# A change to a kernel

A Trainium2 kernel in Tile for eight cores. Each change is traced through the code before it is run; then its result is given, and at the end why.

## The inputs

From the reference program:

~~~python
D_MODEL = 1024
BATCH = 1
SEQ = 2048
DEPTH = 1
CHUNK = 64
GROUP_W = 512
N_GROUPS = 3
D_MIX = N_GROUPS * GROUP_W
H_A = 4
DH_A = GROUP_W // H_A
CONV_K = 4
POOL_WINDOWS = (2, 4, 8, 16)
N_POOL = len(POOL_WINDOWS)
DC_B = GROUP_W // N_POOL
H_C = 4
DH_C = GROUP_W // H_C
N_MEM = 256
EPS = 1e-6
_SIZES = (2 * GROUP_W, GROUP_W, GROUP_W, GROUP_W, 2 * H_A, GROUP_W, GROUP_W, GROUP_W, GROUP_W)
N_IN = sum(_SIZES)
_OFFS = tuple(int(v) for v in np.cumsum(_SIZES)[:-1])
kernel_name = "hybrid_mlstm_pool_memattn_block"
_drawn_inputs = setup_float32
def setup_float32(seed: int = 0) -> dict:
    key = jax.random.key(0)
    ks = jax.random.split(key, 16)
    nrm = jax.random.normal
    f32 = jnp.float32
    x = nrm(ks[0], (BATCH, SEQ, D_MODEL), f32)
    mem = nrm(ks[1], (BATCH, N_MEM, D_MODEL), f32)
    norm_g = 1.0 + 0.1 * nrm(ks[2], (DEPTH, D_MODEL), f32)
    w_in = nrm(ks[3], (DEPTH, D_MODEL, N_IN), f32) * D_MODEL ** -0.5
    b_i = 0.1 * nrm(ks[4], (DEPTH, H_A), f32)
    b_f = jnp.linspace(3.0, 6.0, H_A, dtype=f32)[None, :] + 0.1 * nrm(ks[5], (DEPTH, H_A), f32)
    b_gates = jnp.concatenate([b_i, b_f], axis=-1)
    conv_w = nrm(ks[6], (DEPTH, CONV_K, 2 * GROUP_W), f32) * CONV_K ** -0.5
    conv_b = 0.02 * nrm(ks[7], (DEPTH, 2 * GROUP_W), f32)
    mlstm_norm_g = 1.0 + 0.1 * nrm(ks[8], (DEPTH, GROUP_W), f32)
    pool_w = nrm(ks[9], (DEPTH, N_POOL, DC_B, DC_B), f32) * DC_B ** -0.5
    pool_scale = 1.0 + 0.1 * nrm(ks[10], (DEPTH, GROUP_W), f32)
    mem_norm_g = 1.0 + 0.1 * nrm(ks[11], (DEPTH, D_MODEL), f32)
    w_mem_kv = nrm(ks[12], (DEPTH, D_MODEL, 2 * GROUP_W), f32) * D_MODEL ** -0.5
    w_out = nrm(ks[13], (DEPTH, D_MIX, D_MODEL), f32) * D_MIX ** -0.5
    final_norm_g = 1.0 + 0.1 * nrm(ks[14], (D_MODEL,), f32)
    return {"x": x, "mem": mem, "norm_g": norm_g, "w_in": w_in, "b_gates": b_gates,
            "conv_w": conv_w, "conv_b": conv_b, "mlstm_norm_g": mlstm_norm_g,
            "pool_w": pool_w, "pool_scale": pool_scale, "mem_norm_g": mem_norm_g,
            "w_mem_kv": w_mem_kv, "w_out": w_out, "final_norm_g": final_norm_g}
def setup_float32(seed=0):
    import zlib
    import numpy as np
    out = dict(_drawn_inputs(seed))
    spreads = {}
    factors = {'conv_b': 24.902, 'mem_norm_g': 8.0, 'mlstm_norm_g': 4.166, 'pool_scale': 4.37}
    for name, (base, spread) in spreads.items():
        noise = np.random.default_rng([zlib.crc32(name.encode()), seed]).standard_normal(out[name].shape)
        drawn = base * np.exp(spread * noise) if base else spread * noise
        out[name] = __import__('jax').numpy.asarray(drawn.astype(out[name].dtype))
    for name, factor in factors.items():
        out[name] = (out[name] * factor).astype(out[name].dtype)
    return out
def setup_inputs():
    return {k: jnp.asarray(v).astype(jnp.bfloat16) for k, v in setup_float32(0).items()}
~~~

## The kernel

This version passes the check below. Parts that the changes do not touch are left out, as marked.

~~~python
import numpy as np
import concourse.bass as bass
from concourse import mybir
from concourse.libnrt import (
    PhysicalAddress,
    get_dma_mask_from_physical,
    logical_to_physical_core_id,
)
BF = mybir.dt.bfloat16
F32 = mybir.dt.float32
ALU = mybir.AluOpType
ACT = mybir.ActivationFunctionType
AX = mybir.AxisListType
HALO = 16
NT = 256
NX = NT + HALO
NQ = NT + 3
EPS = 1e-6
QC = 0.25 / float(np.sqrt(128.0))
NEG = -1.0e30
O_Q, O_K, O_V, O_O, O_ZA, O_G, O_U, O_ZB, O_QC, O_ZC = 0, 512, 1024, 1536, 2048, 2560, 2568, 3080, 3592, 4104
WINS = (2, 4, 8, 16)
def input_shard_spec():
    return {"w_mem_kv": (None, None, ("core_a", "core_b", "hbm"))}
def rank_table():
    t = np.zeros((8, 128, 96), np.float32)
    for r in range(8):
# ... lines 28 to 33 left out
        for g, w in enumerate(WINS):
# ... lines 35 to 37 left out
def kernel(tc, ins, outs):
    nc = tc.nc
    out = outs[0]
    P = 128
    x2 = ins["x"][0]
    w_in = ins["w_in"][0].rearrange("(ko p) n -> p ko n", p=P)
    w_out = ins["w_out"][0].rearrange("(ko p) n -> p ko n", p=P)
    wkv_d = ins["w_mem_kv"][0].rearrange("(ko p) n -> p ko n", p=P)
    table = nc.inline_tensor(rank_table(), name="ranktab")
    spid = nc.sync.partition_id()
    apid = nc.scalar.partition_id()
    E = mybir.EngineType
    with (
        tc.sbuf_pool(name="cst", bufs=1) as cp,
        tc.sbuf_pool(name="wts", bufs=1) as wp,
        tc.sbuf_pool(name="wk", bufs=2) as wk,
        tc.psum_pool(name="pj", bufs=5) as pj,
        tc.psum_pool(name="tp", bufs=3) as tp,
        tc.tile_pool(name="dr", bufs=1, space=bass.MemoryType.DRAM) as dr,
# ... lines 57 to 68 stand in the diff
        x_h = x2.rearrange("(t p) d -> p t d", p=HALO)
        nc.sync.dma_start(out=xm[:, 0:1, :], in_=x_t[:, bass.ds(spid * 2, 1), :])
        nc.sync.dma_start(out=xm[:, 1:2, :], in_=x_t[:, bass.ds(spid * 2 + 1, 1), :])
        nc.sync.dma_start(out=xh[:], in_=x_h[:, bass.ds((spid * 16 + 127) % 128, 1), :])
# ... lines 73 to 79 stand in the diff
        def wload(name, lo, after=None):
            t = wp.tile([P, 8, 512], BF, name=name, tag="w", bufs=NW)
            d = nc.sync.dma_start(out=t[:], in_=w_in[:, :, lo : lo + 512])
            if after is not None:
                tc.add_manual_dep(d.ins, after.ins.name, mybir.DependencyInfo(mybir.DependencyClass.Sync, mybir.DependencyReason.DATA), reason="pace")
            return t
        NW = 5
        w_v = wload("w_v", O_V)
        w_k = wload("w_k", O_K)
        memt = cp.tile([P, 2, 1024], BF, name="memt", tag="memres")
        nc.sync.dma_start(out=memt[:], in_=ins["mem"][0].rearrange("(t p) d -> p t d", p=P))
# ... lines 91 to 105 stand in the diff
        nc.gpsimd.memset(v1[:, :, :, 128:129], 1.0)
        ones8 = cp.tile([4, 8], F32, name="ones8")
        nc.vector.memset(ones8[:], 1.0)
        phi = cp.tile([4, 9], F32, name="phi")
        nc.vector.memset(phi[:, 0:1], 0.0)
        fold = cp.tile([P, P], F32, name="fold")
        for i in range(2):
            nc.gpsimd.tensor_tensor(out=fold[:, 64 * i : 64 * i + 64], in0=idf[:, 0:64], in1=idf[:, 64:128], op=ALU.add)
        def rs_act(rs, ssq):
            nc.scalar.activation(out=rs, in_=ssq, func=ACT.Ln, scale=1.0 / 1024, bias=epst[0 : ssq.shape[0], :])
            nc.scalar.activation(out=rs, in_=rs, func=ACT.Exp, scale=-0.5)
        xT = cp.tile([P, 8, NX], BF, name="xT")
        ssx = cp.tile([P, 3], F32, name="ssx")
        rsx = cp.tile([P, 3], F32, name="rsx")
        junka = wk.tile([P, 1024], BF, name="junka", tag="junka", bufs=1)
        junkd = wk.tile([P, 1024], BF, name="junkd", tag="xsh", bufs=1)
        nc.scalar.activation(out=junka[:], in_=xm[:, 0, :], func=ACT.Square, accum_out=ssx[:, 0:1])
        rs_act(rsx[:, 0:1], ssx[:, 0:1])
        nc.vector.scalar_tensor_tensor(out=junkd[:], in0=xm[:, 1, :], scalar=1.0, in1=xm[:, 1, :], op0=ALU.mult, op1=ALU.mult, accum_out=ssx[:, 1:2])
        rs_act(rsx[:, 1:2], ssx[:, 1:2])
        nc.scalar.activation(out=junka[0:HALO, :], in_=xh[:], func=ACT.Square, accum_out=ssx[0:HALO, 2:3])
        rs_act(rsx[0:HALO, 2:3], ssx[0:HALO, 2:3])
# ... lines 128 to 138 stand in the diff
        xs1 = wk.tile([P, 1024], BF, name="xs", tag="xs", bufs=2)
        nc.vector.tensor_scalar(out=xs1[:], in0=xm[:, 1, :], scalar1=rsx[:, 1:2], scalar2=None, op0=ALU.mult)
        xsh = wk.tile([HALO, 1024], BF, name="xsh", tag="xsh", bufs=1)
        nc.vector.tensor_scalar(out=xsh[:], in0=xh[:], scalar1=rsx[0:HALO, 2:3], scalar2=rt[0:HALO, 0:1], op0=ALU.mult, op1=ALU.mult)
        def put_T(xs, np_, col):
            ps = tp.tile([P, 8, np_], BF, name="tpx", tag="tp")
            for k in range(8):
                nc.tensor.transpose(out=ps[:, k, :], in_=xs[0:np_, k * P : (k + 1) * P], identity=idb[0:np_, 0:np_])
            nd = 5 if np_ == P else 8
            nc.vector.tensor_tensor(out=xT[:, 0:nd, col : col + np_], in0=ps[:, 0:nd, :], in1=gcol[:, 0:nd].unsqueeze(2).to_broadcast([P, nd, np_]), op=ALU.mult)
            for k in range(nd, 8):
                nc.scalar.activation(out=xT[:, k, col : col + np_], in_=ps[:, k, :], func=ACT.Copy, scale=gcol[:, k : k + 1])
# ... lines 151 to 166 stand in the diff
                nc.tensor.matmul(ps[:, 0:n], lhsT=w[:, k, lo : lo + P], rhs=xT[:, k, NX - n :], start=(k == 0), stop=(k == 7))
            return ps
        def proj_R(w, t):
            ps = pj.tile([P, 512], F32, name="pjR", tag="pj")
            for k in range(8):
# ... lines 172 to 174 left out
        c_all = cp.tile([P, 8, 516], BF, name="c_all")
        kv_all = cp.tile([P, 8, 256], BF, name="kv_all")
        ev0 = cp.tile([P, 7, 1024], BF, name="ev0")
        ev1 = cp.tile([P, 7, 2, 512], BF, name="ev1")
        with tc.collective(
            replica_groups=[list(range(8))],
            shared_outs=[g_all[:], c_all[:], kv_all[:], ev0[:], ev1[:]],
            sems=3 + 21,
        ) as cc:
# ... lines 184 to 189 left out
            for k in range(8):
                nc.tensor.matmul(gp[0:36, 0:NT], lhsT=wg[:, k, :], rhs=xT[:, k, HALO:], start=(k == 0), stop=(k == 7))
            fa = cp.tile([64, NT], F32, name="fa", tag="faemr")
            fm_ = cp.tile([64, NT], F32, name="fm_")
            f_ = slice(32, 36)
            nc.scalar.activation(out=fa[f_, :], in_=gp[f_, 0:NT], func=ACT.Abs, bias=bg[f_, :])
# ... lines 196 to 201 stand in the diff
            nc.vector.scalar_tensor_tensor(out=ar[:], in0=gp[0:4, 0:NT], scalar=bg[0:4, :], in1=Fc[:], op0=ALU.add, op1=ALU.subtract)
            Am = cp.tile([4, NT], F32, name="Am")
            nc.vector.tensor_tensor_scan(out=Am[:], data0=ar[:], data1=ar[:], initial=NEG, op0=ALU.max, op1=ALU.max)
            gsend = cp.tile([4, 2], F32, name="gsend")
            nc.vector.tensor_copy(out=gsend[:, 0:1], in_=Fc[:, NT - 1 : NT])
            gs_i = nc.vector.tensor_copy(out=gsend[:, 1:2], in_=Am[:, NT - 1 : NT])
            nam = cp.tile([4, 1], F32, name="nam")
            nc.vector.tensor_scalar(out=nam[:], in0=Am[:, NT - 1 : NT], scalar1=-1.0, scalar2=None, op0=ALU.mult)
# ... lines 210 to 220 left out
            def conv_a(w, dst, h, blk):
                ps = proj_T(w, h * P, NQ)
                ac = wk.tile([P, NT], F32, name="cacc", tag="cacc", bufs=3)
                nc.scalar.activation(out=ac[:], in_=ps[:, 0:NT], func=ACT.Identity, scale=cols[:, C_CW + blk : C_CW + blk + 1], bias=cols[:, C_CB + blk : C_CB + blk + 1])
                for j in range(1, 4):
                    nc.vector.scalar_tensor_tensor(out=ac[:], in0=ps[:, j : j + NT], scalar=cols[:, C_CW + 8 * j + blk : C_CW + 8 * j + blk + 1], in1=ac[:], op0=ALU.mult, op1=ALU.add)
                pend.append((dst, h, blk, ac))
            def conv_t():
                dst, h, blk, ac = pend.pop(0)
                th = wk.tile([P, NT], F32, name="cth", tag="cth", bufs=3)
                nc.scalar.activation(out=th[:], in_=ac[:], func=ACT.Tanh, scale=(0.5 / QC if blk < 4 else 0.5))
                pend2.append((dst, h, th, ac))
            def conv_f():
                dst, h, th, ac = pend2.pop(0)
# ... lines 235 to 252 stand in the diff
            for t in range(2):
                xs = wk.tile([P, 1024], BF, name="xs", tag="xs", bufs=2)
                nc.gpsimd.tensor_scalar(out=xs[:], in0=memt[:, t, :], scalar1=mrs[:, t : t + 1], scalar2=None, op0=ALU.mult)
                mxs.append(xs)
            conv_a(w_k, kT, 3, 7)
            conv_t()
            conv_f()
            cps = tp.tile([P, 32], F32, name="cps", tag="tp")
            for t in range(2):
                nc.tensor.transpose(out=cps[:, t * 4 : t * 4 + 4], in_=ar[:, t * P : (t + 1) * P], identity=idf[0:4, 0:4])
                nc.tensor.transpose(out=cps[:, 8 + t * 4 : 12 + t * 4], in_=wr[:, t * P : (t + 1) * P], identity=idf[0:4, 0:4])
            acol = cp.tile([P, 2, 4], F32, name="acol")
            wcol = cp.tile([P, 2, 4], F32, name="wcol")
            nc.vector.tensor_copy(out=acol[:], in_=cps[:, 0:8].rearrange("p (t h) -> p t h", t=2))
            nc.vector.tensor_copy(out=wcol[:], in_=cps[:, 8:16].rearrange("p (t h) -> p t h", t=2))
            conv_t()
# ... lines 269 to 275 stand in the diff
                nc.scalar.activation(out=u[:], in_=ps[:, 0:NX], func=ACT.Copy)
                cur, lo, w = u, 0, 1
                while w < WINS[g]:
                    nxt = wk.tile([P, NX], F32, name=f"s{w}", tag=("sA" if w in (1, 4) else "sB"), bufs=1)
                    n = NX - lo - w
                    nc.gpsimd.tensor_tensor(out=nxt[:, lo + w : NX], in0=cur[:, lo + w : NX], in1=cur[:, lo : lo + n], op=ALU.add)
# ... lines 282 to 292 stand in the diff
                    nc.tensor.transpose(out=ps[:, k, :], in_=mxs[t][:, k * P : (k + 1) * P], identity=idb[:])
                nc.scalar.activation(out=memT[:, :, t * P : (t + 1) * P], in_=ps[:], func=ACT.Copy)
            kr = cp.tile([P, 2, 4, 128], BF, name="kr", tag="krqe")
            def kr_block(h):
                ps = tp.tile([P, 2, P], BF, name="tpk", tag="tp")
                for t in range(2):
                    nc.tensor.transpose(out=ps[:, t, :], in_=kT[:, h, t * P : (t + 1) * P], identity=idb[:])
                for t in range(2):
                    nc.vector.tensor_scalar(out=kr[:, t, h, :], in0=ps[:, t, :], scalar1=wcol[:, t, h : h + 1], scalar2=None, op0=ALU.mult)
            u_block(0)
            kr_block(0)
# ... lines 304 to 310 stand in the diff
            cl = cp.tile([P, 516], BF, name="cl")
            for h in range(4):
                ps = pj.tile([P, 512], F32, name="pjc", tag="pj")
                for t in range(2):
                    nc.tensor.matmul(ps[:, 0:129], lhsT=kr[:, t, h, :], rhs=v1[:, t, h, :], start=(t == 0), stop=(t == 1))
                nc.scalar.activation(out=cl[:, h * 129 : (h + 1) * 129], in_=ps[:, 0:129], func=ACT.Copy)
            mp = pj.tile([P, 512], F32, name="pjm", tag="pj")
            for k in range(8):
# ... lines 319 to 325 stand in the diff
            ps = tp.tile([P, NT], BF, name="tpm2", tag="tp")
            for t in range(2):
                nc.tensor.transpose(out=ps[:, t * P : (t + 1) * P], in_=tmpT[:, t * P : (t + 1) * P], identity=idb[:])
            tmpR = cp.tile([P, NT], BF, name="tmpR")
            nc.vector.tensor_scalar(out=tmpR[:], in0=ps[:], scalar1=rt[:, 18:19], scalar2=None, op0=ALU.mult)
            kvs = cp.tile([P, NT], BF, name="kvs")
            nc.vector.scalar_tensor_tensor(out=kvs[:], in0=tmpT[:], scalar=rt[:, 17:18], in1=tmpR[:], op0=ALU.mult, op1=ALU.add)
# ... lines 333 to 339 stand in the diff
            nc.vector.tensor_tensor(out=gsc[:], in0=gsc[:], in1=rt[0:4, 1:9], op=ALU.add)
            mgx = cp.tile([4, 1], F32, name="mgx")
            nc.vector.tensor_reduce(out=mgx[:], in_=gsc[:], op=ALU.max, axis=AX.X)
            nc.vector.tensor_scalar(out=mgx[:], in0=mgx[:], scalar1=0.0, scalar2=None, op0=ALU.max)
            ftm = cp.tile([4, 8], F32, name="ftm")
            mpv = cp.tile([4, 1], F32, name="mpv")
            nc.vector.tensor_tensor(out=ftm[:], in0=g_all[:, :, 0], in1=rt[0:4, 9:17], op=ALU.mult)
            nc.vector.tensor_reduce(out=mpv[:], in_=ftm[:], op=ALU.add, axis=AX.X)
            nc.vector.tensor_tensor(out=mpv[:], in0=mpv[:], in1=mgx[:], op=ALU.add)
# ... lines 349 to 351 left out
            nc.vector.tensor_scalar(out=rb[:, 0:NT], in0=Am[:], scalar1=mpv[:], scalar2=-1.0, op0=ALU.max, op1=ALU.mult)
            nc.vector.tensor_copy(out=rb[:, 256:257], in_=mpv[:])
            nc.vector.tensor_scalar(out=gsc[:], in0=gsc[:], scalar1=mgx[:], scalar2=None, op0=ALU.subtract)
            nc.scalar.activation(out=rb[:, 257:265], in_=gsc[:], func=ACT.Exp)
            emr = cp.tile([4, NT], F32, name="emr", tag="faemr")
            nc.vector.tensor_tensor(out=emr[:], in0=rb[:, 0:NT], in1=Fc[:], op=ALU.subtract)
            nc.scalar.activation(out=emr[:], in_=emr[:], func=ACT.Exp)
            rbd = dr.tile([4, RB], F32, name="rbd")
# ... lines 360 to 366 stand in the diff
                nc.scalar.activation(out=qcT[:, h, :], in_=ps[:, 0:NT], func=ACT.Copy, scale=float(128.0**-0.5))
            conv_a(w_q, qT, 0, 0)
            qc_block(0)
            conv_a(w_q, qT, 1, 1)
            conv_t()
# ... lines 372 to 384 left out
            nc.sync.dma_start(out=plw[:], in_=ins["pool_w"][0].rearrange("g c d -> c g d"))
            mg = cp.tile([P, 512], BF, name="mg")
            nc.sync.dma_start(out=mg[:], in_=ins["mlstm_norm_g"][0].partition_broadcast(P))
            w_za = wload("w_za", O_ZA)
            w_o = wload("w_o", O_O)
            gf = cp.tile([P, 1024], BF, name="gf")
            nc.sync.dma_start(out=gf[:], in_=ins["final_norm_g"][:].partition_broadcast(P))
# ... lines 392 to 394 left out
            for hf in range(2):
                hs = slice(64 * hf, 64 * hf + 64)
                nc.sync.dma_start(out=gf2[hs, :], in_=ins["final_norm_g"][hf * 512 : hf * 512 + 512].partition_broadcast(64))
                nc.sync.dma_start(out=x2t[hs, :, :], in_=x_q[:, bass.ds(spid * 4 + 2, 2), hf * 512 : hf * 512 + 512])
            wo = []
            for i in range(3):
                t = wp.tile([P, 4, 1024], BF, name=f"wo{i}", tag="w", bufs=NW)
                j = (i + 1) % 3
                nc.sync.dma_start(out=t[:], in_=w_out[:, 4 * j : 4 * j + 4, :])
                wo.append(t)
# ... lines 405 to 407 left out
            def w_block(h):
                nc.scalar.activation(out=WT[:, h, 0:256], in_=bc[:, h, 0:256], func=ACT.Exp, bias=acol[:, 0, h : h + 1])
                nc.scalar.activation(out=WT[:, h, 256:384], in_=bc[:, h, 128:256], func=ACT.Exp, bias=acol[:, 1, h : h + 1])
                for d in range(2):
                    blk = WT[:, h, 256 * d : 256 * d + 128]
                    nc.gpsimd.affine_select(out=blk, in_=blk, pattern=[[1, P]], compare_op=ALU.is_ge, fill=0.0, base=0, channel_multiplier=-1)
            def silu2(dst, ps, n):
                th = wk.tile([P, 512], F32, name="zth", tag="zth", bufs=2)
                nc.scalar.activation(out=th[:, 0:n], in_=ps[:, 0:n], func=ACT.Tanh, scale=0.5)
                nc.vector.scalar_tensor_tensor(out=dst, in0=th[:, 0:n], scalar=1.0, in1=ps[:, 0:n], op0=ALU.add, op1=ALU.mult)
            ycT = cp.tile([P, 4, NT], BF, name="ycT")
            pns, ptss = {}, {}
            def att_s(h):
# ... lines 421 to 427 stand in the diff
                for t in range(2):
                    nc.scalar.activation(out=pn[:, t, :], in_=sp[:, t * 256 : (t + 1) * 256], func=ACT.Exp, bias=nmx[:, t : t + 1], accum_out=sm[:, t : t + 1])
                pns[h] = (pn, sm)
            def att_n(h):
                pn, sm = pns[h]
                nc.vector.reciprocal(out=sm[:], in_=sm[:])
                for t in range(2):
                    nc.vector.tensor_scalar(out=pn[:, t, :], in0=pn[:, t, :], scalar1=sm[:, t : t + 1], scalar2=None, op0=ALU.mult)
            def att_t(h):
                pn, sm = pns[h]
                pt = tp.tile([P, 2, NT], BF, name="tpp", tag="tp")
                for t in range(2):
                    for m in range(2):
                        nc.tensor.transpose(out=pt[:, m, t * P : (t + 1) * P], in_=pn[:, t, m * P : (m + 1) * P], identity=idb[:])
                pts = wk.tile([P, 2, NT], BF, name="pts", tag="pts", bufs=3)
                if h % 2 == 0:
                    nc.vector.tensor_copy(out=pts[:], in_=pt[:])
                else:
                    nc.scalar.activation(out=pts[:], in_=pt[:], func=ACT.Copy)
                ptss[h] = pts
            def att_y(h):
                ps = pj.tile([P, 512], F32, name="pjy", tag="pj")
                for m in range(2):
                    nc.tensor.matmul(ps[:, 0:NT], lhsT=kv_all[:, 4 + h, m * P : (m + 1) * P], rhs=ptss[h][:, m, :], start=(m == 0), stop=(m == 1))
                nc.vector.scalar_tensor_tensor(out=ycT[:, h, :], in0=ps[:, 0:NT], scalar=0.5, in1=szc[:, h, :], op0=ALU.mult, op1=ALU.mult)
            szc = cp.tile([P, 4, NT], BF, name="szc")
            def zc_block(h):
                ps = proj_T(w_zc, h * P, NT)
                silu2(szc[:, h, :], ps, NT)
            ST = cp.tile([P, 4, 384], BF, name="ST")
            def s_block(h):
                ps = pj.tile([P, 512], F32, name="pjs", tag="pj")
                nc.tensor.matmul(ps[:, 0:256], lhsT=kT[:, h, 0:P], rhs=qT[:, h, :], start=True, stop=True)
                nc.tensor.matmul(ps[:, 256:384], lhsT=kT[:, h, P:NT], rhs=qT[:, h, P:NT], start=True, stop=True)
                nc.vector.tensor_tensor(out=ST[:, h, :], in0=ps[:, 0:384], in1=WT[:, h, :], op=ALU.mult)
            def qe_block(h):
                eb = wk.tile([P, NT], BF, name="eb", tag="eb")
                nc.scalar.activation(out=eb[:], in_=bc[:, h, 0:256], func=ACT.Exp, bias=bc[:, h, 256:257])
# ... lines 466 to 486 stand in the diff
                ps2 = pj.tile([P, 512], F32, name="pjp", tag="pj")
                nc.tensor.matmul(ps2[:, 0:NT], lhsT=plw[:, g, :], rhs=pTs[g][:], start=True, stop=True)
                nc.vector.scalar_tensor_tensor(out=ybT[:, g, :], in0=ps2[:, 0:NT], scalar=cols[:, C_PS + g : C_PS + g + 1], in1=szbs[g][:], op0=ALU.mult, op1=ALU.mult)
            zc_block(0)
            att_s(0)
# ... lines 492 to 531 stand in the diff
            st = {}
            nc.gpsimd.tensor_scalar(out=mg[:], in0=mg[:], scalar1=0.25, scalar2=None, op0=ALU.mult)
            def za_block(t):
                ps = proj_R(w_za, t)
                silu2(gza[:, t, :], ps, 512)
                nc.gpsimd.tensor_tensor(out=gza[:, t, :], in0=gza[:, t, :], in1=mg[:], op=ALU.mult)
# ... lines 538 to 540 left out
            def h_block(t):
                pr = wk.tile([P, 4, 128], F32, name="pr", tag="pr", bufs=2)
                den = wk.tile([P, 4], F32, name="den", tag="den", bufs=2)
                ssq = wk.tile([P, 4], F32, name="hss", tag="hss", bufs=2)
                for hp in range(2):
                    ps = pj.tile([P, 2, 256], F32, name="pjh", tag="pj")
                    for i in range(2):
# ... lines 548 to 554 left out
                        nc.tensor.matmul(o_, lhsT=qE[:, h, t * P : (t + 1) * P], rhs=cprev[:, h, :], start=False, stop=True)
                    hs = slice(2 * hp, 2 * hp + 2)
                    nc.vector.scalar_tensor_tensor(
                        out=pr[:, hs, :], in0=tho[:, t, hp * 256 : (hp + 1) * 256].rearrange("p (h d) -> p h d", h=2),
                        scalar=1.0, in1=ps[:, :, 0:128], op0=ALU.add, op1=ALU.mult)
                    nc.vector.scalar_tensor_tensor(out=den[:, hs], in0=ps[:, :, 128], scalar=-1.0, in1=emc[:, t, hs], op0=ALU.mult, op1=ALU.max)
                    nc.vector.tensor_tensor(out=den[:, hs], in0=ps[:, :, 128], in1=den[:, hs], op=ALU.max)
                    for i in range(2):
                        h = 2 * hp + i
                        junk = wk.tile([P, 128], BF, name="hjunk", tag="hjunk")
                        nc.scalar.activation(out=junk[:], in_=pr[:, h, :], func=ACT.Square, accum_out=ssq[:, h : h + 1])
                nc.vector.tensor_tensor(out=den[:], in0=den[:], in1=den[:], op=ALU.mult)
                nc.vector.tensor_scalar(out=den[:], in0=den[:], scalar1=EPS, scalar2=None, op0=ALU.mult)
                st[t] = (pr, den, ssq)
            def rh_block(t):
                pr, den, ssq = st[t]
                rh = wk.tile([P, 4], F32, name="rh", tag="rh", bufs=2)
                nc.vector.scalar_tensor_tensor(out=rh[:], in0=ssq[:], scalar=1.0 / 512, in1=den[:], op0=ALU.mult, op1=ALU.add)
                nc.scalar.activation(out=rh[:], in_=rh[:], func=ACT.Ln)
                nc.scalar.activation(out=rh[:], in_=rh[:], func=ACT.Exp, scale=-0.5)
                ya = wk.tile([P, 512], BF, name="ya", tag="ya", bufs=2)
                for h in range(4):
                    nc.vector.scalar_tensor_tensor(out=ya[:, h * P : (h + 1) * P], in0=pr[:, h, :], scalar=rh[:, h : h + 1], in1=gza[:, t, h * P : (h + 1) * P], op0=ALU.mult, op1=ALU.mult)
                st[t] = ya
            def ya_block(t):
                ps = tp.tile([P, 4, P], BF, name="tpy", tag="tp")
                for h in range(4):
                    nc.tensor.transpose(out=ps[:, h, :], in_=st[t][:, h * P : (h + 1) * P], identity=idb[:])
                nc.scalar.activation(out=yaT[:, :, t * P : (t + 1) * P], in_=ps[:], func=ACT.Copy)
            cps2 = tp.tile([P, 32], F32, name="cps2", tag="tp")
            for t in range(2):
                nc.tensor.transpose(out=cps2[:, t * 4 : t * 4 + 4], in_=emr[:, t * P : (t + 1) * P], identity=idf[0:4, 0:4])
# ... lines 587 to 593 stand in the diff
            za_block(0)
            h_block(1)
            za_block(1)
# ... lines 597 to 604 stand in the diff
            def send(buf, src, base):
                for arm in tc.SwitchCoreId([E.Pool], n=256):
                    lg = lambda r: logical_to_physical_core_id(arm.logical - arm.logical % 8 + r, arm.node_id_4, trn_type="TRN2")
                    me = arm.logical % 8
                    dst, s = lg(0), int(arm) % 128
                    if me == 0:
                        cc.wait_entry_barrier(synchronizes=[buf])
                        for r in range(1, 8):
                            n = bin(get_dma_mask_from_physical(lg(r), dst)).count("1")
                            cc.wait_inc(s_o[base + r - 1], n, acquire=[buf[:, r - 1]])
                    else:
                        pa = PhysicalAddress.from_phys(dst)
                        cc.remote_dma(buf[:, me - 1], src, remote_sem=s_o[base + me - 1], pid=pa.pnc, routing_id=pa.rid,
                                      dma_engine_mask=get_dma_mask_from_physical(s, dst))
            xn = wk.tile([P, 1024], F32, name="xn", tag="xn", bufs=1)
            ssq = wk.tile([P, 4], F32, name="oss", tag="oss", bufs=1)
            pss = [pj.tile([P, 512], F32, name=f"pjo{i}", tag="pj") for i in range(2)]
# ... lines 622 to 626 left out
                    for hf in range(2):
                        nc.tensor.matmul(pss[hf][:], lhsT=yT[:, k, 0:P], rhs=wt[:, k, hf * 512 : hf * 512 + 512], start=(wi == 0 and k == 0), stop=(wi == 2 and k == 3))
            for hf in range(2):
                hsl = slice(hf * 512, hf * 512 + 512)
                nc.vector.tensor_tensor(out=xn[:, hsl], in0=pss[hf][:], in1=xm[:, 0, hsl], op=ALU.add)
                nc.scalar.activation(out=junka[:, 0:512], in_=xn[:, hsl], func=ACT.Square, accum_out=ssq[:, hf : hf + 1])
# ... lines 633 to 640 stand in the diff
                    wt, yT = seq[wi]
                    for k in range(4):
                        for hf in range(2):
                            nc.tensor.matmul(ps[64 * hf : 64 * hf + 64, :], lhsT=yT[:, k, rsl], rhs=wt[:, k, hf * 512 : hf * 512 + 512], start=(wi == 0 and k == 0), stop=(wi == 2 and k == 3))
            def z_a(a, ps):
                xn1 = wk.tile([P, 512], F32, name="xn1", tag="xn1", bufs=2)
                sq1 = wk.tile([P, 1], F32, name="sq1", tag="sq1", bufs=2)
                nc.vector.tensor_tensor(out=xn1[:], in0=ps[:], in1=x2t[:, a, :], op=ALU.add)
                nc.scalar.activation(out=junka[:, 0:512], in_=xn1[:], func=ACT.Square, accum_out=sq1[:])
                return xn1, sq1
            def z_b(a, xn1, sq1):
                rs1 = wk.tile([P, 1], F32, name="rs1", tag="rs1", bufs=2)
                fp = tp.tile([P, 1], F32, name="tpf", tag="tp")
                nc.tensor.matmul(fp[:], lhsT=fold[:], rhs=sq1[:], start=True, stop=True)
                rs_act(rs1[:], fp[:])
                nc.vector.scalar_tensor_tensor(out=res1[:, a, :], in0=xn1[:], scalar=rs1[:], in1=gf2[:], op0=ALU.mult, op1=ALU.mult)
                send(ev1[:, :, a, :], res1[:, a, :], 7 + 7 * a)
            def z_out(a):
                for hf, eng, pid in ((0, nc.sync, spid), (1, nc.scalar, apid)):
                    hs, hsl = slice(64 * hf, 64 * hf + 64), slice(hf * 512, hf * 512 + 512)
                    eng.dma_start(out=out1[:, 0, 2 + a, hsl], in_=res1[hs, a, :], cond=(pid < 1))
                    for g in ((0, 1, 2), (3, 4, 5, 6)):
                        eng.dma_start(out=out1[:, 1 + g[0] : 2 + g[-1], 2 + a, hsl], in_=ev1[hs, g[0] : g[-1] + 1, a, :], cond=(pid < 1))
            z0 = pj.tile([P, 512], F32, name="pjz", tag="pj")
            z_mm(0, z0, (0, 1, 2))
            t0 = z_a(0, z0)
            z1 = pj.tile([P, 512], F32, name="pjz", tag="pj")
            z_mm(1, z1, (0, 1))
            z_b(0, *t0)
# ... lines 670 to 676 stand in the diff
            z_out(1)
~~~

## The check

Each version is built for the chip and then run in the instruction-level simulator with its race detector on. The run must end, and the outputs must be finite and agree with the reference within bounds. A version can fail by a data race, a semaphore race, a deadlock, NaN or inf, wrong values, a read of memory that it has not written, or a refusal by the build. The simulator fills memory that was never written with NaN and refuses most reads of bytes that still belong to an earlier tile. Tile gives a tile its slot at its first write; tiles of one tag take their slots in the order in which the code first writes them, while other ready work may be reordered; a deadlock over slots is found when the kernel is built.

## Change 1, to the kernel above

~~~diff
--- before.py
+++ after.py
@@ -57,12 +57,20 @@
         tc.manual_schedule(engines={E.PE, E.Activation, E.DVE, E.Pool, E.SP}),
     ):
         nc.scalar.preload_act_table_set("natural_log_exp_and_others")
-        vecs = cp.tile([60, P], BF, name="vecs")
-        nc.scalar.dma_start(out=vecs[0:8, :], in_=ins["norm_g"][0].rearrange("(k p) -> k p", p=P))
-        nc.scalar.dma_start(out=vecs[8:16, :], in_=ins["mem_norm_g"][0].rearrange("(k p) -> k p", p=P))
-        nc.scalar.dma_start(out=vecs[16:24, :], in_=ins["conv_b"][0].rearrange("(k p) -> k p", p=P))
-        nc.scalar.dma_start(out=vecs[24:28, :], in_=ins["pool_scale"][0].rearrange("(k p) -> k p", p=P))
-        nc.scalar.dma_start(out=vecs[28:60, :], in_=ins["conv_w"][0].rearrange("j (k p) -> (j k) p", p=P))
+        vec_a = cp.tile([16, P], BF, name="vec_a")
+        nc.scalar.dma_start(out=vec_a[0:8, :], in_=ins["norm_g"][0].rearrange("(k p) -> k p", p=P))
+        nc.scalar.dma_start(out=vec_a[8:16, :], in_=ins["mem_norm_g"][0].rearrange("(k p) -> k p", p=P))
+        idf = cp.tile([P, P], F32, name="idf")
+        nc.gpsimd.memset(idf[:], 1.0)
+        nc.gpsimd.affine_select(out=idf[:], in_=idf[:], pattern=[[-1, P]], compare_op=ALU.is_equal, fill=0.0, base=0, channel_multiplier=1)
+        idb = cp.tile([P, P], BF, name="idb")
+        nc.vector.tensor_copy(out=idb[:], in_=idf[:])
+        epst = cp.tile([P, 1], F32, name="epst")
+        nc.gpsimd.memset(epst[:], EPS)
+        vec_b = cp.tile([44, P], BF, name="vec_b")
+        nc.gpsimd.dma_start(out=vec_b[0:8, :], in_=ins["conv_b"][0].rearrange("(k p) -> k p", p=P))
+        nc.gpsimd.dma_start(out=vec_b[8:12, :], in_=ins["pool_scale"][0].rearrange("(k p) -> k p", p=P))
+        nc.gpsimd.dma_start(out=vec_b[12:44, :], in_=ins["conv_w"][0].rearrange("j (k p) -> (j k) p", p=P))
         xm = cp.tile([P, 2, 1024], BF, name="xm")
         xh = cp.tile([HALO, 1024], BF, name="xh", tag="cfxh")
         x_t = x2.rearrange("(t p) d -> p t d", p=P)
@@ -73,7 +81,7 @@
         rt = cp.tile([P, 96], F32, name="rt")
         nc.sync.dma_start(out=rt[:], in_=table[bass.ds(spid, 1), :, :].rearrange("a p k -> p (a k)"))
         wgt = cp.tile([P, 8, 8], BF, name="wgt")
-        nc.gpsimd.dma_start(out=wgt[:], in_=w_in[:, :, O_G : O_G + 8])
+        nc.sync.dma_start(out=wgt[:], in_=w_in[:, :, O_G : O_G + 8])
         bgt = cp.tile([64, 1], BF, name="bgt")
         nc.gpsimd.dma_start(out=bgt[0:4, :], in_=ins["b_gates"][0, 0:4].unsqueeze(1))
         nc.gpsimd.dma_start(out=bgt[32:36, :], in_=ins["b_gates"][0, 4:8].unsqueeze(1))
@@ -91,15 +99,8 @@
         wkv = wp.tile([P, 8, 128], BF, name="wkv")
         nc.sync.dma_start(out=wkv[:], in_=wkv_d)
         w_u = wload("w_u", O_U)
-        idf = cp.tile([P, P], F32, name="idf")
-        nc.gpsimd.memset(idf[:], 1.0)
-        nc.gpsimd.affine_select(out=idf[:], in_=idf[:], pattern=[[-1, P]], compare_op=ALU.is_equal, fill=0.0, base=0, channel_multiplier=1)
-        idb = cp.tile([P, P], BF, name="idb")
-        nc.vector.tensor_copy(out=idb[:], in_=idf[:])
         mhalf = cp.tile([P, 8], F32, name="mhalf")
         nc.gpsimd.memset(mhalf[:], -0.5)
-        epst = cp.tile([P, 1], F32, name="epst")
-        nc.gpsimd.memset(epst[:], EPS)
         wg = cp.tile([P, 8, 36], BF, name="wg")
         nc.vector.memset(wg[:], 0.0)
         v1 = cp.tile([P, 2, 4, 129], BF, name="v1")
@@ -128,11 +129,11 @@
         wps = pj.tile([P, 512], F32, name="pjw", tag="pj")
         for i in range(8):
             nc.tensor.matmul(wps[:], lhsT=xm[:, 0, 0:P], rhs=xm[:, 0, 0:512], start=True, stop=True)
+        C_NG, C_MG, C_CB, C_PS, C_CW = 0, 8, 16, 24, 28
+        cols = cp.tile([P, 60], F32, name="cols")
         vps = tp.tile([P, 64], BF, name="tpv", tag="tp")
-        nc.tensor.transpose(out=vps[:, 0:60], in_=vecs[:], identity=idb[0:60, 0:60])
-        cols = cp.tile([P, 60], F32, name="cols")
-        nc.vector.tensor_copy(out=cols[:], in_=vps[:, 0:60])
-        C_NG, C_MG, C_CB, C_PS, C_CW = 0, 8, 16, 24, 28
+        nc.tensor.transpose(out=vps[:, 0:16], in_=vec_a[:], identity=idb[0:16, 0:16])
+        nc.vector.tensor_copy(out=cols[:, 0:16], in_=vps[:, 0:16])
         gcol = cols[:, C_NG : C_NG + 8]
         xs0 = wk.tile([P, 1024], BF, name="xs", tag="xs", bufs=2)
         nc.vector.tensor_scalar(out=xs0[:], in0=xm[:, 0, :], scalar1=rsx[:, 0:1], scalar2=None, op0=ALU.mult)
@@ -151,16 +152,19 @@
         put_T(xs0, P, HALO)
         put_T(xs1, P, HALO + P)
         put_T(xsh, HALO, 0)
+        vps = tp.tile([P, 64], BF, name="tpv2", tag="tp")
+        nc.tensor.transpose(out=vps[:, 0:44], in_=vec_b[:], identity=idb[0:44, 0:44])
+        bg = cp.tile([64, 1], F32, name="bg")
+        nc.vector.tensor_copy(out=bg[0:4, :], in_=bgt[0:4, :])
+        nc.vector.tensor_copy(out=bg[32:36, :], in_=bgt[32:36, :])
+        nc.vector.tensor_copy(out=wg[:, :, 0:4], in_=wgt[:, :, 0:4])
+        nc.vector.tensor_copy(out=wg[:, :, 32:36], in_=wgt[:, :, 4:8])
+        nc.vector.tensor_copy(out=cols[:, 16:60], in_=vps[:, 0:44])
         nc.vector.tensor_scalar(out=cols[:, C_CB : C_CB + 4], in0=cols[:, C_CB : C_CB + 4], scalar1=QC, scalar2=None, op0=ALU.mult)
         for j in range(4):
             c0 = C_CW + 8 * j
             nc.vector.tensor_scalar(out=cols[:, c0 : c0 + 4], in0=cols[:, c0 : c0 + 4], scalar1=QC, scalar2=None, op0=ALU.mult)
         nc.vector.tensor_scalar(out=cols[:, C_PS : C_PS + 4], in0=cols[:, C_PS : C_PS + 4], scalar1=0.5, scalar2=None, op0=ALU.mult)
-        bg = cp.tile([64, 1], F32, name="bg")
-        nc.vector.tensor_copy(out=bg[0:4, :], in_=bgt[0:4, :])
-        nc.vector.tensor_copy(out=bg[32:36, :], in_=bgt[32:36, :])
-        nc.vector.tensor_copy(out=wg[:, :, 0:4], in_=wgt[:, :, 0:4])
-        nc.vector.tensor_copy(out=wg[:, :, 32:36], in_=wgt[:, :, 4:8])
         def proj_T(w, lo, n=NX):
             ps = pj.tile([P, 512], F32, name="pjT", tag="pj")
             for k in range(8):
@@ -196,6 +200,9 @@
             nc.vector.tensor_scalar(out=fm_[f_, :], in0=gp[f_, 0:NT], scalar1=bg[f_, :], scalar2=0.0, op0=ALU.add, op1=ALU.min)
             nc.scalar.activation(out=fa[f_, :], in_=fa[f_, :], func=ACT.Exp, scale=-1.0)
             nc.scalar.activation(out=fa[f_, :], in_=fa[f_, :], func=ACT.Ln, bias=1.0)
+            msq = cp.tile([P, 2], F32, name="msq")
+            for t in range(2):
+                nc.scalar.activation(out=junka[:], in_=memt[:, t, :], func=ACT.Square, accum_out=msq[:, t : t + 1])
             Fc = cp.tile([4, NT], F32, name="Fc")
             nc.vector.tensor_tensor_scan(out=Fc[:], data0=fm_[f_, :], data1=fa[f_, :], initial=0.0, op0=ALU.add, op1=ALU.subtract)
             ar = cp.tile([4, NT], F32, name="ar")
@@ -235,18 +242,15 @@
                 nc.vector.scalar_tensor_tensor(out=dst[:, h, :], in0=th[:], scalar=1.0, in1=ac[:], op0=ALU.add, op1=ALU.mult)
             pend2 = []
             memT = cp.tile([P, 8, NT], BF, name="memT")
-            msq = cp.tile([P, 2], F32, name="msq")
             mrs = cp.tile([P, 2], F32, name="mrs")
             nc.gpsimd.tensor_tensor(out=wkv[:], in0=wkv[:], in1=cols[:, C_MG : C_MG + 8].unsqueeze(2).to_broadcast([P, 8, 128]), op=ALU.mult)
             conv_a(w_k, kT, 0, 4)
             conv_a(w_k, kT, 1, 5)
             conv_t()
             conv_f()
-            nc.scalar.activation(out=junka[:], in_=memt[:, 0, :], func=ACT.Square, accum_out=msq[:, 0:1])
             conv_a(w_k, kT, 2, 6)
             conv_t()
             conv_f()
-            nc.scalar.activation(out=junka[:], in_=memt[:, 1, :], func=ACT.Square, accum_out=msq[:, 1:2])
             nc.gpsimd.tensor_scalar(out=mrs[:], in0=msq[:], scalar1=1.0 / 1024, scalar2=EPS, op0=ALU.mult, op1=ALU.add)
             nc.gpsimd.tensor_tensor(out=mrs[:], in0=mrs[:], in1=mhalf[:, 0:2], op=ALU.pow)
             mxs = []
@@ -269,7 +273,7 @@
             conv_f()
             w_zc = wload("w_zc", O_ZC)
             w_zb = wload("w_zb", O_ZB)
-            us, pTs = [], []
+            pTs = []
             def u_block(g):
                 ps = proj_T(w_u, g * P)
                 u = wk.tile([P, NX], F32, name="u", tag="u", bufs=2)
@@ -282,11 +286,9 @@
                     cur, lo, w = nxt, lo + w, 2 * w
                 nc.gpsimd.tensor_tensor(out=cur[:, 16:32], in0=cur[:, 16:32], in1=rt[:, 32 + g * 16 : 48 + g * 16], op=ALU.mult)
                 pT = wk.tile([P, NT], BF, name="pT", tag="pT", bufs=4)
-                us.append((cur, u, pT, g))
+                nc.gpsimd.tensor_scalar(out=cur[:, 16:NX], in0=cur[:, 16:NX], scalar1=1.0 / WINS[g], scalar2=None, op0=ALU.mult)
+                nc.gpsimd.tensor_tensor(out=pT[:], in0=cur[:, 16:NX], in1=u[:, 16:NX], op=ALU.subtract)
                 pTs.append(pT)
-            def u_fin():
-                cur, u, pT, g = us.pop(0)
-                nc.vector.scalar_tensor_tensor(out=pT[:], in0=cur[:, 16:NX], scalar=1.0 / WINS[g], in1=u[:, 16:NX], op0=ALU.mult, op1=ALU.subtract)
             def m_block(t):
                 ps = tp.tile([P, 8, P], BF, name="tpm", tag="tp")
                 for k in range(8):
@@ -304,7 +306,6 @@
             kr_block(1)
             m_block(0)
             u_block(1)
-            u_fin()
             kr_block(2)
             kr_block(3)
             m_block(1)
@@ -319,7 +320,6 @@
                 nc.tensor.matmul(mp[:, 0:NT], lhsT=wkv[:, k, :], rhs=memT[:, k, :], start=(k == 0), stop=(k == 7))
             tmpT = cp.tile([P, NT], BF, name="tmpT")
             nc.scalar.activation(out=tmpT[:], in_=mp[:, 0:NT], func=ACT.Copy)
-            u_fin()
             inc = cc.remote_dma_broadcast_einops(c_all[:], cl[:], remote_sem=s_c, repeat="R p f -> S p R f")
             cc.wait_inc(s_c, inc, acquire=[c_all[:]])
             u_block(2)
@@ -333,7 +333,6 @@
             inc = cc.remote_dma_broadcast_einops(kv_all[:], kvs[:], remote_sem=s_kv, repeat="R p f -> S p R f")
             cc.wait_inc(s_kv, inc, acquire=[kv_all[:]])
             u_block(3)
-            u_fin()
             gsc = cp.tile([4, 8], F32, name="gsc")
             nc.vector.tensor_tensor_scan(out=phi[:, 1:9], data0=ones8[:], data1=g_all[:, :, 0], initial=0.0, op0=ALU.mult, op1=ALU.add)
             nc.vector.tensor_tensor(out=gsc[:], in0=g_all[:, :, 1], in1=phi[:, 0:8], op=ALU.subtract)
@@ -360,7 +359,6 @@
             nc.scalar.dma_start(out=rbd[:], in_=rb[:])
             bc = cp.tile([P, 4, RB], F32, name="bc")
             nc.scalar.dma_start(out=bc[:], in_=rbd[:].partition_broadcast(P))
-            u_fin()
             qcT = cp.tile([P, 4, NT], BF, name="qcT")
             def qc_block(h):
                 ps = proj_T(w_qc, h * P, NT)
@@ -421,7 +419,7 @@
                 sp = pj.tile([P, 512], F32, name="pja", tag="pj")
                 nmx = wk.tile([P, 2], F32, name="nmx", tag="nmx", bufs=4)
                 sm = wk.tile([P, 2], F32, name="sm", tag="sm", bufs=4)
-                pn = wk.tile([P, 2, 256], BF, name="pn", tag="pn", bufs=3)
+                pn = wk.tile([P, 2, 256], BF, name="pn", tag="pn", bufs=4)
                 for t in range(2):
                     nc.tensor.matmul(sp[:, t * 256 : (t + 1) * 256], lhsT=qcT[:, h, t * P : (t + 1) * P], rhs=kv_all[:, h, :], start=True, stop=True)
                 nc.vector.tensor_reduce(out=nmx[:], in_=sp[:].rearrange("p (t m) -> p t m", t=2), op=ALU.max, axis=AX.X, negate=True)
@@ -466,21 +464,29 @@
                 nc.gpsimd.tensor_tensor(out=qE[:, h, :], in0=qT[:, h, :], in1=eb[:], op=ALU.mult)
             cprev = cp.tile([P, 4, 129], BF, name="cprev")
             cf = cp.tile([P, 4, 129], F32, name="cf", tag="cfxh")
-            def c_block(rs_):
-                for r in rs_:
-                    src = c_all[:, r, :].rearrange("p (h d) -> p h d", h=4)
-                    wsc = bc[:, :, 257 + r : 258 + r].to_broadcast([P, 4, 129])
+            def c_dve(h):
+                for r in range(7):
+                    src = c_all[:, r, h * 129 : (h + 1) * 129]
+                    wsc = bc[:, h, 257 + r : 258 + r]
                     if r == 0:
-                        nc.gpsimd.tensor_tensor(out=cf[:], in0=src, in1=wsc, op=ALU.mult)
+                        nc.vector.tensor_scalar(out=cf[:, h, :], in0=src, scalar1=wsc, scalar2=None, op0=ALU.mult)
                     else:
-                        ct = wk.tile([P, 4, 129], F32, name="ct", tag="ct", bufs=1)
+                        nc.vector.scalar_tensor_tensor(out=(cprev if r == 6 else cf)[:, h, :], in0=src, scalar=wsc, in1=cf[:, h, :], op0=ALU.mult, op1=ALU.add)
+            def c_pool():
+                for r in range(7):
+                    src = c_all[:, r, 258:516].rearrange("p (h d) -> p h d", h=2)
+                    wsc = bc[:, 2:4, 257 + r : 258 + r].to_broadcast([P, 2, 129])
+                    if r == 0:
+                        nc.gpsimd.tensor_tensor(out=cf[:, 2:4, :], in0=src, in1=wsc, op=ALU.mult)
+                    else:
+                        ct = wk.tile([P, 2, 129], F32, name="ct", tag="ct", bufs=1)
                         nc.gpsimd.tensor_tensor(out=ct[:], in0=src, in1=wsc, op=ALU.mult)
-                        nc.gpsimd.tensor_tensor(out=(cprev if r == 6 else cf)[:], in0=cf[:], in1=ct[:], op=ALU.add)
+                        nc.gpsimd.tensor_tensor(out=(cprev if r == 6 else cf)[:, 2:4, :], in0=cf[:, 2:4, :], in1=ct[:], op=ALU.add)
             ybT = cp.tile([P, 4, NT], BF, name="ybT")
             szbs = {}
             def zb_block(g):
                 ps = proj_T(w_zb, g * P, NT)
-                szb = wk.tile([P, NT], BF, name="szb", tag="szb", bufs=2)
+                szb = wk.tile([P, NT], BF, name="szb", tag="szb", bufs=4)
                 silu2(szb[:], ps, NT)
                 szbs[g] = szb
             def yb_block(g):
@@ -492,40 +498,38 @@
             w_block(0)
             zc_block(1)
             att_s(1)
+            w_block(1)
             att_n(0)
-            w_block(1)
-            s_block(0)
             zc_block(2)
             att_s(2)
+            w_block(2)
             att_n(1)
-            w_block(2)
-            s_block(1)
+            zc_block(3)
             att_t(0)
-            zc_block(3)
+            att_s(3)
             w_block(3)
-            s_block(2)
             att_n(2)
+            zb_block(0)
             att_t(1)
-            qe_block(0)
-            qe_block(1)
-            zb_block(0)
             att_y(0)
-            att_s(3)
-            s_block(3)
-            qe_block(2)
-            qe_block(3)
-            c_block(range(7))
+            for h in range(4):
+                qe_block(h)
+            c_pool()
+            att_n(3)
             zb_block(1)
+            att_t(2)
+            att_y(1)
+            c_dve(0)
+            zb_block(2)
             yb_block(0)
-            att_t(2)
-            att_n(3)
-            att_y(1)
-            zb_block(2)
-            yb_block(1)
             att_t(3)
             att_y(2)
             zb_block(3)
-            yb_block(2)
+            yb_block(1)
+            att_y(3)
+            s_block(0)
+            s_block(1)
+            c_dve(1)
             gza = cp.tile([P, 2, 512], BF, name="gza")
             tho = cp.tile([P, 2, 512], BF, name="tho")
             yaT = cp.tile([P, 4, NT], BF, name="yaT")
@@ -587,7 +591,9 @@
             emc = cp.tile([P, 2, 4], F32, name="emc")
             nc.vector.tensor_copy(out=emc[:], in_=cps2[:, 0:8].rearrange("p (t h) -> p t h", t=2))
             o_block(0)
-            att_y(3)
+            s_block(2)
+            s_block(3)
+            yb_block(2)
             yb_block(3)
             o_block(1)
             h_block(0)
@@ -597,8 +603,9 @@
             nc.scalar.preload_act_table_set("natural_log_exp_and_others")
             rh_block(0)
             rh_block(1)
-            res0 = cp.tile([P, 1024], BF, name="res0")
-            res1 = cp.tile([P, 2, 512], BF, name="res1")
+            res = cp.tile([P, 2048], BF, name="res", tag="memres")
+            res0 = res[:, 0:1024]
+            res1 = res[:, 1024:2048].rearrange("p (a n) -> p a n", a=2)
             out0 = out[0].rearrange("(r t p) d -> p r t d", t=2, p=P)
             out1 = out[0].rearrange("(r t p) d -> p r t d", t=4, p=64)
             seq = ((wo_b, ybT), (wo_c, ycT), (wo_a, yaT))
@@ -633,8 +640,8 @@
             rs = wk.tile([P, 1], F32, name="ors", tag="ors", bufs=1)
             nc.vector.tensor_tensor(out=ssq[:, 2:3], in0=ssq[:, 0:1], in1=ssq[:, 1:2], op=ALU.add)
             rs_act(rs[:], ssq[:, 2:3])
-            nc.vector.scalar_tensor_tensor(out=res0[:], in0=xn[:], scalar=rs[:], in1=gf[:], op0=ALU.mult, op1=ALU.mult)
-            send(ev0, res0[:], 0)
+            nc.vector.scalar_tensor_tensor(out=res0, in0=xn[:], scalar=rs[:], in1=gf[:], op0=ALU.mult, op1=ALU.mult)
+            send(ev0, res0, 0)
             def z_mm(a, ps, wis):
                 rsl = slice(P + 64 * a, P + 64 * a + 64)
                 for wi in wis:
@@ -670,7 +677,7 @@
             z_mm(1, z1, (2,))
             t1 = z_a(1, z1)
             z_b(1, *t1)
-            nc.sync.dma_start(out=out0[:, 0, 0, :], in_=res0[:], cond=(spid < 1))
+            nc.sync.dma_start(out=out0[:, 0, 0, :], in_=res0, cond=(spid < 1))
             for g in ((0, 1), (2, 3), (4, 5, 6)):
                 nc.sync.dma_start(out=out0[:, 1 + g[0] : 2 + g[-1], 0, :], in_=ev0[:, g[0] : g[-1] + 1, :], cond=(spid < 1))
             z_out(0)
~~~

### Trace

Step 1. Hunks in order.
- `vecs` [60,P] becomes `vec_a` [16,P] (scalar queue) and `vec_b` [44,P] (gpsimd queue); `idf`, `idb`, `epst` move up.
- `wgt` load moves from gpsimd to sync.
- `cols` is filled in two parts, through `tpv` and a new tag-`tp` tile `tpv2`; `bg` and `wg` copies move slightly.
- The `msq` Squares move up into the gate section.
- `us`/`u_fin` go; Pool now does the scale and subtract.
- `pn` bufs 3 to 4, `szb` bufs 2 to 4.
- `c_block` becomes `c_dve(h)` and `c_pool()`; `ct` shrinks.
- The attention, zb, s, qe and yb order is rewritten.
- `res0`/`res1` become views of `res`, tag `memres`, shared with `memt`.

Step 2. Do the split columns land where the constants say? `vec_b` rows 0:8 are conv_b, 8:12 pool_scale, 12:44 conv_w. `cols[:, 16:60]` receives `vps[:, 0:44]`, so conv_b is at 16:24, pool_scale at 24:28, conv_w at 28:60. These match `C_CB, C_PS, C_CW = 16, 24, 28`. `vec_a` gives norm_g at 0:8 and mem_norm_g at 8:16. All 60 columns are covered.

Step 3. Is any column read before its write? `put_T` reads `gcol`, which is `cols[:, 0:8]`, after the first copy. The QC and 0.5 scalings touch 16 and up, and stand after the second copy. The `wkv` product on Pool reads 8:16, from the first part. The `[0:16,0:16]` and `[0:44,0:44]` identities match the transposed partition counts. Each bf16 transpose writes an even, unit-step run, 16 or 44, which is the form the Trainium skill (PSUM) says lands each element at its own address.

Step 4. Does `tpv2` wedge the three `tp` slots? First writes run tpv, tpx, tpx, tpx, tpv2. The fourth takes the slot of tpv, freed by the `cols[:, 0:16]` copy; the fifth takes that of the first tpx, freed by its DVE and ACT evacuations. Each stands earlier in code, so nothing waits on a later instruction.

Step 5. Moved setup. `epst` is memset before `rs_act`, and `idf` before `fold` and `idb`. `wgt` is a plain bf16 copy, legal on the sync queue. It has 128 × 8 = 1024 short runs, 64 per engine over 16, far below the 65,535 limit. `wg` is zeroed before its column copies. `bg` rows 0:4 and 32:36 are written before the `ar` and `fa` reads.

Step 6. The `msq` Squares: are `memt` and `junka` ready? `memt` is filled by a sync DMA placed earlier, and no earlier sync load shown needs ACT to get past this point. `junka` is a scratch output on ACT both before and after. `msq` columns 0 and 1 are both written before Pool reads `msq[:]` for `mrs`. Tile orders these by the tile access.

Step 7. `u_block` by hand. g=0: w=1 makes `s1` in tag sA, lo=1, w=2, and the loop ends; `cur[:, 16:32]` is multiplied by `rt`, then `cur[:, 16:272]` is scaled by 1/2 in place, and `pT = cur - u`. g=1 ends in sB; g=3 goes sA, sB, sA, sB with w=1,2,4,8 and lo=15, so column 16 is valid. The arithmetic equals the removed `(cur * 1/w) - u`. Pool touches only SBUF.

Could a slot remain held? sA and sB have one buffer each; now every reader of `cur` stands within its own block. Four `u_block` calls had four `u_fin` calls, all removed. `pT` has four slots for four tiles, held until `yb_block`. This is less demanding than before.

Step 8. `c_dve`, r=0: `cf[:,h,:] = src * wsc`, with `src` [P,129] and `wsc = bc[:, h, 257:258]`, a [P,1] fp32 scalar. r=3 adds into `cf`; r=6 writes `cprev[:, h, :]` from `cf`. Both SBUF inputs start at partition 0, so the hazard of the VectorE page on differing start quadrants does not arise. `c_pool` takes `c_all[:, r, 258:516]`, which is heads 2 and 3 (2×129 = 258), with `bc[:, 2:4, ...]` broadcast. Calls are `c_dve(0)`, `c_dve(1)`, `c_pool()`, so all four `cprev` heads are written before `h_block`.

Do DVE and Pool collide in `cf`? Heads 0, 1 against 2:4 are disjoint bytes. `cf` takes the slot of `xh`, whose last read is the `xsh` scaling far earlier. Pool reads its own partitions only, so no core needs another core's output.

Step 9. The new order, by head. `att_s` 0,1,2,3 each follow or precede only their own needs (`qcT`, `kv_all`). n0 precedes t0, n1 t1, n2 t2, and n3 stands before t3. t0 precedes y0, t1 y1, t2 y2, t3 y3. `zc_block(h)` precedes each `att_y(h)`. All four y calls precede the output matmuls.

`pn`: four tiles in four slots, so s3 ahead of t1 does not block. `pts` has three slots: t0, t1, t2, and t3 reuses that of t0 after y0. `szb`: zb0 to zb3 in four slots; yb2 and yb3 come late but need no reuse. With two slots, zb2 before yb0 would have waited on a later reader; bufs=4 closes that.

Step 10. `s_block`: 0 and 1 come after all `w_block`s, 2 and 3 after `o_block(0)`, and all before `h_block(0)`. yb 0,1,2,3 all occur. `qe_block` 0 to 3 write `qE` in the `kr` slot, after the `cl` matmuls. Each `pj` tile in these blocks is evacuated within its own block, so five banks do not form a cycle. Are the `w` slots affected? The `wo` loads wait on old weights; `zb_block(3)` needs nothing issued later on the sync queue in printed lines. The allocations of `WT` and `x2t` are left out.

Step 11. `res` over `memt`: both are 4096 bytes per partition. The last reads of `memt` are the Pool scalings into `mxs`, long before `res0` is written. `res0` is columns 0:1024 and `res1` is 1024:2048 viewed as [P,2,512], so `res1[hs, a, :]` still names 512 columns. The DMA reads of `res0` and writes of `res1` are disjoint. `send(ev0, res0, 0)` passes an access pattern, as `res0[:]` did. Does another tile hold tag `memres`? None in printed lines; the left-out lines cannot be checked.

Step 12. Space: `res` removes 4096 bytes, `ct` about 1032; `pn` adds 512, `szb` 1024, the split vectors 256. The total falls.

Step 13. No fault was found. The riskiest new access is `res` taking the `memt` slot while remote DMAs read one half of it; it is closed by the disjoint halves `res[:, 0:1024]` and `res[:, 1024:2048]` and by the early last read of `memt`. Next is the late yb order, closed by `szb` `bufs=4`. The forecast is a pass, with remaining doubt in the left-out allocations.

Verdict before the run: it passes the check (chance of passing: 83 in 100).

### Result

The version passed the check.

## Why change 1 passed

A near version deadlocked:

~~~text
concourse.bass_interp.DeadlockException: Deadlock detected!
Tile pjy_979 (needed by I-980, InstMatmult from kernel.py::449) is waiting for a slot of tag 'pj' of pool 'pj' (bufs=5); all of that tag's slots are held by pjT_936, pjT_963, pjp_949, pjp_976, pjy_959.
Tile szb_945 (needed by I-948, InstTensorScalarPtr from kernel.py::415) is waiting for a slot of tag 'szb' (without tag= or offset=, a tile's tag is its name) of pool 'wk' (bufs=2); all of that tag's slots are held by szb_856, szb_914.
If the tiles on a line above must be live at the same time, raise bufs= for their tag or give some of them another tag.
[cut]
~~~

From that version to this one:

~~~diff
--- before.py
+++ after.py
@@ -487,5 +487,5 @@
             def zb_block(g):
                 ps = proj_T(w_zb, g * P, NT)
-                szb = wk.tile([P, NT], BF, name="szb", tag="szb", bufs=2)
+                szb = wk.tile([P, NT], BF, name="szb", tag="szb", bufs=4)
                 silu2(szb[:], ps, NT)
                 szbs[g] = szb
~~~

The easiest place to break was the gate buffer `szb`. In the new order `zb_block(2)` is written before `yb_block(0)`, and `yb_block(0)` is the last reader of the first `szb` tile. The calls run `zb_block(0)`, `zb_block(1)`, `zb_block(2)`, `yb_block(0)`, `zb_block(3)`, `yb_block(1)`, with `yb_block(2)` and `yb_block(3)` only after `o_block(0)`. `tag="szb", bufs=4` gives the four tiles four slots, so no write waits on a reader that comes later.

The near version has `bufs=2` on that line and differs nowhere else. Its message says `szb_945` waits for a slot while `szb_856` and `szb_914` hold both; these are likely the tiles of `zb_block(2)`, `zb_block(0)` and `zb_block(1)`. The waiting `I-948` is likely the `scalar_tensor_tensor` of `silu2`, on the Vector engine. The read that would free a slot is in `yb_block(0)`, on the same engine and later in the code.

The five full `pj` slots follow from that stall: `pjT_936`, `pjp_949`, `pjy_959`, `pjT_963` and `pjp_976` all await a Vector read, so `pjy_979` finds none. The message reports only that both slots of the tag are held; that a slot is held until its tile's last reader is done is Tile's rule, and the order comes from the code.

On a chip. No chip run of this version is shown, and a pass in the simulator leaves that open.

The trace in hindsight. The forecast was right. Step 9 decided it: "With two slots, zb2 before yb0 would have waited on a later reader; bufs=4 closes that" is what the near run shows.

Step 12 is false in one number: "`pn` adds 512". A `pn` tile is 2 × 256 bf16, or 1024 bytes per partition, so the fourth slot adds 1024. Growth is 1024 + 1024 + 256 = 2304 bytes against 4096 + 1032 = 5128 saved, so the total still falls.

In step 10, "`qE` in the `kr` slot" rests on an allocation that is left out; only the tag `krqe` of `kr` is printed. The pass settles the doubts about the left-out allocations, in steps 10 and 11, for the check.

To carry over. When a reordering lets producers run ahead of their consumers on the same engine, with its order fixed as by `manual_schedule`, count for each tag the tiles already written whose last reader still comes later in the new order, and compare the largest count with `bufs`. A full tag next to a stuck one may only be a consequence of the same stall.
